# A change to a kernel

A Trainium2 kernel in raw Bass. Each change is traced through the code before it is run; then its result is given, and at the end why.

## The inputs

From the reference program:

~~~python
D_MODEL = 1024
BATCH = 1
SEQ = 1024
DEPTH = 1
PLE_DIM = 256
MLA_HEADS = 4
QK_NOPE_DIM = 128
QK_ROPE_DIM = 64
QK_HEAD_DIM = QK_NOPE_DIM + QK_ROPE_DIM
V_HEAD_DIM = 128
Q_LORA_RANK = 256
KV_LORA_RANK = 128
ROPE_THETA = 10000.0
MLA_WIDTH = MLA_HEADS * V_HEAD_DIM
Q_BLOCK = 128
MLSTM_HEADS = 4
MLSTM_HEAD_DIM = 128
MLSTM_WIDTH = MLSTM_HEADS * MLSTM_HEAD_DIM
CONV_WIDTH = 4
CHUNK = 64
D_MIX = MLA_WIDTH + MLSTM_WIDTH
IN_SIZES = (Q_LORA_RANK, KV_LORA_RANK, QK_ROPE_DIM, MLSTM_WIDTH, MLSTM_WIDTH, MLSTM_WIDTH, MLSTM_WIDTH, MLSTM_HEADS, MLSTM_HEADS)
D_IN = sum(IN_SIZES)
D_FF = ((8 * D_MODEL + 3 * 256 - 1) // (3 * 256)) * 256
EPS = 1e-6
N_MIXERS = 2
POOL_EXPAND = 2
D_POOL = POOL_EXPAND * D_MODEL
POOL_WINDOWS = (2, 4, 8, 16)
N_POOL_GROUPS = len(POOL_WINDOWS)
POOL_GROUP = D_POOL // N_POOL_GROUPS
HEAD_DIM = 64
N_HEADS = D_MODEL // HEAD_DIM
N_KV = 4
HPG = N_HEADS // N_KV
D_ATT = N_HEADS * HEAD_DIM
D_KV = N_KV * HEAD_DIM
N_BRANCH = 3
def setup_inputs(seed=0):
    out = dict(first_inputs(seed))
    for name, value in second_inputs(seed + 1).items():
        if name != "x":
            out[name + "_2"] = value
    return out
def setup_inputs(seed=0):
    import zlib
    import numpy as np
    out = dict(_drawn_inputs(seed))
    spreads = {}
    factors = {'q_norm': 5.979,
     'kv_norm': 3.629,
     'conv_b': 18.407,
     'gate_bias_i': 200.0,
     'ln_g_2': 21.896,
     'ln_b_2': 22.506,
     'pool_scale_2': 73.297,
     'mlstm_norm': 7.061}
    for name, (base, spread) in spreads.items():
        noise = np.random.default_rng([zlib.crc32(name.encode()), seed]).standard_normal(out[name].shape)
        drawn = base * np.exp(spread * noise) if base else spread * noise
        out[name] = __import__('jax').numpy.asarray(drawn.astype(out[name].dtype))
    for name, factor in factors.items():
        out[name] = (out[name] * factor).astype(out[name].dtype)
    return out
~~~

## The kernel

This version passes the check below. Parts that the changes do not touch are left out, as marked.

~~~python
from contextlib import ExitStack
import concourse.bass as bass
from concourse import mybir
F32 = mybir.dt.float32
F32R = mybir.dt.float32r
I32 = mybir.dt.int32
ACT = mybir.ActivationFunctionType
ALU = mybir.AluOpType
AX = mybir.AxisListType
P = 128
S = 1024
D = 1024
HALF = 512
TB = S // P
# ... lines 15 to 34 left out
ALPHA = 2.0 ** 0.25
# ... lines 36 to 39 left out
KB = 1024
# ... lines 41 to 48 left out
        self.sem, self.at = sem, 0
    def mark(self, instruction):
        instruction.then_inc(self.sem, 1)
        self.at = self.at + 1
# ... lines 53 to 57 left out
def build(nc, a, out):
    ctx = ExitStack()
    with ctx:
        def sem(name):
            return ctx.enter_context(nc.semaphore(name))
        Z = 200 * KB + 8000
        ARENA = Z + 15 * KB
        base = 1152
        ctx.enter_context(nc.sbuf_tensor("arena", [P, ARENA // 4], F32))
        def at(name, shape, offset, dt=F32):
            return nc.alloc_sbuf_tensor_at(name, shape, dt, offset=base + offset)
        A, B, C, E, M = 56 * KB, 120 * KB, 152 * KB, 184 * KB, 200 * KB
        SLOT = [0, 16 * KB, 32 * KB, C, C + 16 * KB]
        S2 = SLOT[2]
        w_hi = [at(f"w_hi{s}", [P, 2048], SLOT[s], F32R) for s in range(5)]
        w_lo = [at(f"w_lo{s}", [P, 2048], SLOT[s] + 8 * KB, F32R) for s in range(5)]
# ... lines 74 to 79 left out
        SPARE = M + 2560
        causal = at("causal", [P, P], SPARE)
        cols = at("cols", [P, 304], SPARE + 4224)
# ... lines 83 to 107 left out
        u_hi = at("u_hi", [P, KD, S], A, F32R)
        u_lo = at("u_lo", [P, KD, S], A + 32 * KB, F32R)
# ... lines 110 to 112 left out
        rot = at("rot", [P, S], SPARE)
        c_q = at("c_q", [P, 2, S], S2)
        c_kv = at("c_kv", [P, S], S2 + 8 * KB)
        c_q_hi = at("c_q_hi", [P, 2, S], SLOT[0], F32R)
        c_q_lo = at("c_q_lo", [P, 2, S], S2, F32R)
        c_kv_hi = at("c_kv_hi", [P, S], SLOT[0] + 8 * KB, F32R)
        c_kv_lo = at("c_kv_lo", [P, S], S2 + 8 * KB, F32R)
        k_pe = at("k_pe", [P, S], S2 + 12 * KB)
# ... lines 121 to 138 left out
        wq_hi = at("wq_hi", [P, 2, WQ], SLOT[0] + 12 * KB, F32R)
        wkv_hi = at("wkv_hi", [P, NOPE + VH], SLOT[0] + 12 * KB + 8 * WQ, F32R)
        q_n_hi = at("q_n_hi", [P, S], A, F32R)
        q_n_lo = at("q_n_lo", [P, S], SLOT[1], F32R)
        q_pe = at("q_pe", [P, S], A + 4 * KB)
        q_pe_lo = at("q_pe_lo", [P, S], A + 4 * KB, F32R)
        q_pe_hi = at("q_pe_hi", [P, S], SLOT[1] + 4 * KB, F32R)
        k_n_hi = at("k_n_hi", [P, S], A + 8 * KB, F32R)
        k_n_lo = at("k_n_lo", [P, S], SLOT[1] + 8 * KB, F32R)
        k_pe_hi = at("k_pe_hi", [P, S], A + 36 * KB, F32R)
        k_pe_lo = at("k_pe_lo", [P, S], SLOT[1] + 12 * KB, F32R)
        v_n = at("v_n", [P, TB, P], A + 12 * KB)
        probs = at("probs", [P, 2, S], A + 16 * KB)
        probs_t = at("probs_t", [P, TB, P], A + 24 * KB)
        mq_h = at("mq_h", [P, S], A + 28 * KB)
        mk_h = at("mk_h", [P, S], A + 32 * KB)
        r_b = at("r_b", [P, S], A + 40 * KB)
        h_nat = at("h_nat", [P, TB, P + 1], A + 44 * KB)
        sink = at("sink", [P, P], A + 44 * KB + 4 * TB * (P + 1))
        O1 = A + 49 * KB
# ... lines 159 to 167 left out
        x_blk = at("x_blk", [P, D], SLOT[1])
        h1_blk = at("h1_blk", [P, D], SLOT[1] + 4 * KB)
        f_blk = at("f_blk", [P, D], SLOT[1] + 8 * KB)
        ffn_gain = at("ffn_gain", [P, D], SLOT[1] + 12 * KB)
        post_gain = at("post_gain", [P, D], SPARE)
        f_part = [[(at(f"f_hi{k}{n}", [P, 4, HALF], A + 32 * KB * n + 16 * KB * k, F32R),
                    at(f"f_lo{k}{n}", [P, 4, HALF], A + 32 * KB * n + 16 * KB * k + 8 * KB, F32R))
# ... lines 175 to 177 left out
                 for i, o in enumerate(f_sum_at)]
        f_raw = [at(f"fs_raw{i}", [P, 4, HALF], o + 8 * KB) for i, o in enumerate(f_sum_at)]
        f_raw.append(at("fs_raw3", [P, 4, HALF], C))
        f_sum.append(f_part[0][1])
        f_tmp = at("f_tmp", [P, 4, HALF], C + 16 * KB)
        y = at("y", [P, TB, D], B)
        f_copy = at("f_copy", [P, 4, HALF], C)
        silu_g = at("silu_g", [P, 4, HALF], C + 8 * KB)
        hid = at("hid", [P, 4, HALF], C + 16 * KB)
        raw_w = [stage, at("raw_w1", [P, 2, 1024], SLOT[1])]
        w_sum = [at("w_sum0", [P, 4, HALF], SLOT[1] + 8 * KB), at("w_sum1", [P, 4, HALF], C + 24 * KB)]
        ring_at = [4 * KB * i for i in range(4)] + [S2 + 4 * KB * i for i in range(4)]
        ring = [(at(f"ring_hi{i}", [P, HALF], o, F32R), at(f"ring_lo{i}", [P, HALF], o + 2 * KB, F32R))
                for i, o in enumerate(ring_at)]
        hid_in = [at("hid_in0", [P, 4, HALF], A), at("hid_in1", [P, 4, HALF], A + 24 * KB)]
        hid_hi = [at("hid_hi0", [P, 2, S], E, F32R), at("hid_hi1", [P, 2, S], A + 8 * KB, F32R)]
        hid_lo = [at("hid_lo0", [P, 2, S], E + 8 * KB, F32R), at("hid_lo1", [P, 2, S], A + 16 * KB, F32R)]
        p_nat = at("p_nat", [P, TB, PLE], C)
        p_hi = at("p_hi", [P, 2, S], S2, F32R)
        p_lo = at("p_lo", [P, 2, S], S2 + 8 * KB, F32R)
        junk2 = at("junk2", [P, D], C + 8 * KB)
        h1_in = at("h1_in", [P, TB, D], A + 32 * KB)
        ffn_post_gain = at("ffn_post_gain", [P, D], SPARE)
        pp = at("pp", [P, KD, S], C)
        h2_hi = at("h2_hi", [P, KD, S], A, F32R)
        h2_lo = at("h2_lo", [P, KD, S], A + 32 * KB, F32R)
        sig = at("sig", [P, 2, HALF], S2 + 12 * KB)
# ... lines 205 to 215 stand in the diff
        u_row = [at("u_row0", [P, W1], Z + 8320), at("u_row1", [P, W1], C + 8 * KB + 8 * W1)]
        z_buf = at("z_buf", [P, 4, HALF], C)
        win = at("win", [P, 2, W1], C + 8 * KB)
        y2 = at("y2", [P, TB, D], A + 32 * KB)
        m_in = at("m_in", [P, 4, S], B)
        z_in = at("z_in", [P, 2, 4, HALF], B + 16 * KB)
        m_lo = at("m_lo", [P, 4, S], A, F32R)
        m_hi = at("m_hi", [P, 4, S], A + 16 * KB, F32R)
        g_hi = at("g_hi", [P, 4, S], C, F32R)
        g_lo = at("g_lo", [P, 4, S], C + 16 * KB, F32R)
        gt = at("gt", [P, 2, HALF], Z)
        ln_gain = at("ln_gain", [P, D], E)
        ln_bias = at("ln_bias", [P, D], E + 4 * KB)
        ln_sink = at("ln_sink", [P, D], E + 8 * KB)
        ln_dev = at("ln_dev", [P, 2, D], Z + 4 * KB)
        ps = ctx.enter_context(nc.psum_tensor("ps", [P, 8, HALF], F32))
        psf = ps[:].rearrange("p b n -> p (b n)")
        gate_dram = nc.dram_tensor("gate_rows", [4, HEADS, S], F32, kind="Internal").ap()
        h1_dram = nc.dram_tensor("h1_rows", [S, D], F32, kind="Internal").ap()
        x3_dram = nc.dram_tensor("x3_rows", [S, D], F32, kind="Internal").ap()
        m_dram = nc.dram_tensor("m_rows", [8, P, 2 * S], F32, kind="Internal").ap()
        z_dram = nc.dram_tensor("z_rows", [8, P, 4 * HALF], F32, kind="Internal").ap()
        hid_dram = nc.dram_tensor("hid_rows", [FG, P, 4 * HALF], F32, kind="Internal").ap()
        row_sd = sem("row_sd")
        rows_full = sem("rows_full")
        rows_hi = sem("rows_hi")
        rows_split = sem("rows_split")
# ... lines 243 to 286 left out
        pg_full, sig_ready, x3_ready, x3_hi_ready, x3_split = map(sem, (
            "pg_full", "sig_ready", "x3_ready", "x3_hi_ready", "x3_split"))
        out_full, y2_added, out_tile_used = map(sem, ("out_full", "y2_added", "out_tile_used"))
        xr_full, xr_ready, xr_stored, xr_last = map(sem, ("xr_full", "xr_ready", "xr_stored", "xr_last"))
        xs_ready, xs_hi_ready, xs_split = map(sem, ("xs_ready", "xs_hi_ready", "xs_split"))
        c11_ready, pm_ready, zs_ready, z_stored = map(sem, ("c11_ready", "pm_ready", "zs_ready", "z_stored"))
        m_stored = [sem("m_stored0"), sem("m_stored1")]
        m_back = [sem("m_back0"), sem("m_back1")]
        z_back, y2_in = sem("z_back"), sem("y2_in")
        pm_hi_ready, pm_split = sem("pm_hi_ready"), sem("pm_split")
        grp_full, gt_ready, g_hi_ready, g_split = map(sem, ("grp_full", "gt_ready", "g_hi_ready", "g_split"))
        ln_mean, ln_shift, ln_normed, ln_gained, out_ready, pool_rows_ready, out_stored = map(sem, (
            "ln_mean", "ln_shift", "ln_normed", "ln_gained", "out_ready", "pool_rows_ready", "out_stored"))
        dve_own = Chain(sem("dve_own"))
        act_own = Chain(sem("act_own"))
        T_OUT, T_PLE, T_PG, T_POOL = 10, 14, 15, 19
        def k_rows(w):
            return w.rearrange("(k p) n -> p k n", p=P)
        w_in, w_out, w_gate, w_up, w_down = a["w_in"][0], a["w_out"][0], a["w_gate"][0], a["w_up"][0], a["w_down"][0]
        w_pp, w_pg = a["w_ple_proj"][0], a["w_ple_gate"][0]
        pw_in, pw_grp, pw_out = a["pool_w_in_2"][0], a["pool_w_grp_2"][0], a["pool_w_out_2"][0]
        def half_cols(w, h, c0):
            return k_rows(w)[:, 4 * h:4 * h + 4, bass.ds(c0, 256)]
        def half_rows(w, h, r0):
            return w[bass.ds(r0 + P * h, P), :]
        def wcols(s, k, m):
            c = k * 256 + m * P
            return w_hi[s][:, c:c + P], w_lo[s][:, c:c + P]
        N_QUADS = 2 * FG - 2
        POOL_QUADS = 16
# ... lines 317 to 323 stand in the diff
            return 8 + 7 * q + (4 * FG if isinstance(q, int) and q >= N_QUADS else 0)
        PHASE = (1, 3, 2, 0)
        def pool_col(q):
# ... lines 327 to 333 stand in the diff
            r = 0 if t < 2 else (t - 1) % 2
            return raw_w[r][:, k, :].rearrange("p (k n) -> p k n", k=4)[:, :, c * P:(c + 1) * P]
        def raw_landed(t):
            return 32 if t == 0 else 32 * (t // 2) if t % 2 == 0 else 32 * ((t - 1) // 2 + 2)
        def score_bank(i):
            return 6 * HALF if i < 4 else P if i == 4 else 0
        slot_of = (0, 2, 4, 3)
        def msplit_at(t, e):
            return (1 + t + 2 * e if t < 2 else 2 * t + e + 1)
        def sp_program(sp):
            def load(t, sources):
                for h in range(2):
                    sp.wait_ge(parted[h], t)
                    src, view = sources(h)
                    sp.dma_start(view, src).then_inc(staged[h], 16)
            def cols_tile(w, c0):
                return lambda h: (half_cols(w, h, c0), stage[:, h, :].rearrange("p (k n) -> p k n", k=4))
            def rows_tile(w, r0):
                return lambda h: (half_rows(w, h, r0), stage[:, h, :])
            def x_rows(t):
                sp.dma_start(x_nat[:, t, :], a["x"][0, t * P:(t + 1) * P, :]).then_inc(rows_in[t], 16)
            def column(dst, src):
                sp.dma_start(dst, src, **SMALL).then_inc(cols_in, 16)
            src, view = zip(*(cols_tile(w_in, 0)(h) for h in range(2)))
            for t in range(2):
                x_rows(t)
            for h in range(2):
# ... lines 361 to 475 left out
                rows = h1_dram[2 * b * P:2 * (b + 1) * P, :].rearrange("(t p) n -> p t n", p=P)
                sp.dma_start(h1_in[:, 2 * b:2 * b + 2, :], rows).then_inc(rows_in[b], 16)
            sp.wait_ge(quad_summed, 4 * N_QUADS)
            sp.dma_start(p_nat[:], a["p"][0, 0].rearrange("(t p) c -> p t c", p=P)).then_inc(p_in, 16)
            down_loads(3, 1)
            with sp.Fori(2, 5, 1) as i:
                for e in range(2):
                    down_loads(2 * i + e, e)
            down_loads(FG - 1, 0)
            sp.wait_ge(w_split, 7 * N_QUADS + 8 + 4 * FG - 4)
            load(T_PLE, rows_tile(w_pp, 0))
            def grp_load(g):
                grp = pw_grp.rearrange("g c d -> (g c) d")
                load(T_POOL + 3 * g, lambda h: (
                    grp[GW * PHASE[g] + 256 * h:GW * PHASE[g] + 256 * h + 256, :].rearrange("(k p) n -> p k n", p=P),
                    stage[:, h, :].rearrange("p (k n) -> p k n", k=2)))
            def m_load(g):
                for e in range(2):
                    sp.dma_start(m_in[:, 2 * e:2 * e + 2, :].rearrange("p c n -> p (c n)"), m_dram[2 * g + e]).then_inc(m_back[e], 16)
            def z_load(g):
                for e in range(2):
                    sp.dma_start(z_in[:, e, :, :].rearrange("p b n -> p (b n)"), z_dram[2 * g + e]).then_inc(z_back, 16)
            load(T_PG, cols_tile(w_pg, 0))
            for j in range(1, 4):
                load(T_PG + j, cols_tile(w_pg, 256 * j))
            for h in range(2):
                sp.wait_ge(parted[h], T_POOL)
# ... lines 503 to 514 stand in the diff
                    if q < POOL_QUADS:
                        sp.wait_ge(w_split, blocks_split(N_QUADS + q - 2) + 7)
                        load_raw(q % 2, raw_cols(q % 2, pw_in, pool_col(q)))
                if i == 7:
                    sp.wait_ge(w_split, blocks_split(LAST_Q) + 7)
                    grp_load(0)
                    for c in range(2):
                        sp.wait_ge(m_stored[c], 16 * 2)
                    sp.wait_ge(prod_full, quad_full(LAST_Q, 0))
                    m_load(0)
                for c in range(2):
                    sp.wait_ge(pm_ready, 2 * i + c + 1)
                    sp.dma_start(m_dram[i][:, c * S:(c + 1) * S], u_row[c][:, HALO:W1]).then_inc(m_stored[c], 16)
                if i == 7:
                    sp.wait_ge(z_stored, 16 * 2)
                    sp.wait_ge(prod_full, quad_full(LAST_Q, 4))
                    z_load(0)
                sp.wait_ge(zs_ready, 4 * i + 4)
                sp.dma_start(z_dram[i], z_buf[:].rearrange("p b n -> p (b n)")).then_inc(z_stored, 16)
            def out_load(g, r):
# ... lines 535 to 541 stand in the diff
            out_load(0, 1)
            for c in range(2):
                sp.wait_ge(m_stored[c], 16 * 8)
            sp.wait_ge(z_stored, 16 * 8)
            for g in range(1, GROUPS):
                grp_load(g)
                sp.wait_ge(pm_split, 4 * g)
                m_load(g)
                sp.wait_ge(gt_ready, 8 * g)
                z_load(g)
                out_load(g, 0)
                out_load(g, 1)
            sp.dma_start(ln_gain[:], a["ln_g_2"][0].partition_broadcast(P)).then_inc(gains_in, 16)
            sp.dma_start(ln_bias[:], a["ln_b_2"][0].partition_broadcast(P)).then_inc(gains_in, 16)
            for t in STORE_ORDER:
                earlier = sum(e < t for e in POOL_BIAS)
                if t in POOL_BIAS:
                    sp.wait_ge(pool_rows_ready, earlier + 1)
                else:
                    sp.wait_ge(out_ready, t - earlier + 1)
                sp.dma_start(out[0, t * P:(t + 1) * P, :], y2[:, t, :]).then_inc(out_stored, 16)
            sp.wait_ge(out_stored, 16 * TB)
        def half(n):
            return slice(n * HALF, (n + 1) * HALF)
        def pool_program(pool):
            g = nc.gpsimd
            own = Chain(consts)
# ... lines 569 to 734 left out
            pool.wait_ge(pg_full, 4)
            part(T_PG + 2, 0, landed(T_PG + 2))
            pool.wait_ge(pg_full, 8)
            part(T_PG + 3, 1, landed(T_PG + 3))
            pool.wait_ge(raw_in[0], pool_landed(0))
            pool.wait_ge(pg_full, 12)
            pool.wait_ge(w_summed, 4 * N_QUADS + 4)
            for o in FIRST_ORDER:
                src = wblock(3, o // 6, 0 if o == 0 else 1) if o in (0, 4, 6) else w_sum_first[:, SUM_OF[o], :]
                split_block(o, src)
            pool.wait_ge(xs_split, 3)
# ... lines 746 to 774 left out
        def pe_program(pe):
# ... lines 776 to 891 left out
            def scores(h, s):
# ... lines 893 to 897 left out
                for c0, c1 in ((0, min(edge, (i + 1) * P)), (edge, (i + 1) * P)):
# ... lines 899 to 903 left out
                    for j, (q, k) in enumerate(passes):
                        last = mm(psf[:, o + c0:o + c1], q[:, blk], k[:, cs], start=(j == 0), stop=(j == 5))
                        if j == 0 and c1 == (i + 1) * P:
                            mm(psf[:, o + i * P:o + c1], ident_r[:], causal_r[:], start=False, stop=False)
                last.then_inc(s_full, 1)
            def probs_transposed(h, s):
# ... lines 910 to 914 left out
                for j in range(Q_ORDER[s] + 1):
                    last = tr(psf[:, 1024 + j * P:1024 + (j + 1) * P],
# ... lines 917 to 1017 left out
            def whole_quad(bank0, slot0, order, first):
                for b in order:
# ... lines 1020 to 1026 left out
                    for k in range(KD):
# ... lines 1028 to 1030 left out
                        terms.append((w_h[:, cs], w_l[:, cs], f_h[:, k % 4, :], f_l[:, k % 4, :]))
# ... lines 1032 to 1116 left out
                          w_lo[1][:, k * 1024 + m * P:k * 1024 + (m + 1) * P],
                          p_hi[:, k, ts], p_lo[:, k, ts]) for k in range(2)]
                three(ps[:, j % 4, :], terms).then_inc(pp_full, 1)
                if j in H2_AFTER:
                    h2_transposed(H2_AFTER[j])
            def x3_rows(t):
                b = ROW_BANK[t]
                for k in range(KD):
                    last = tr(ps[:, b + k // 4, (k % 4) * P:(k % 4 + 1) * P], x_raw[:, k, t * P:(t + 1) * P], ident[:])
                last.then_inc(xr_full, 1)
            pe.wait_ge(rows_split, 32 + 2 * TB)
            for i in range(4):
                tile_ready(T_PG + i)
                for j in range(4):
                    b = 4 * (i % 2) + j
                    if i == 0:
                        pe.wait_ge(pp_taken, 12 + j + 1)
                    if i >= 2:
                        pe.wait_ge(sig_ready, 4 * (i - 2) + j + 1)
                    proj_t(b, i % 2, j % 2, j // 2, h2_hi, h2_lo).then_inc(pg_full, 1)
                    if i == 3 and j == 2:
                        pe.wait_ge(sig_ready, 12)
                        pe.wait_ge(x3_ready, 14)
                        x3_rows(0)
                        x3_rows(1)
            pe.wait_ge(sig_ready, 14)
            x3_rows(2)
# ... lines 1144 to 1150 stand in the diff
                    x3_rows(3)
# ... lines 1152 to 1169 stand in the diff
            pe.wait_ge(xr_ready, 8)
            quad(N_QUADS + 1, 4, x_factors)
            for i in range(1, 8):
                q = N_QUADS + 2 * i
                pe.wait_ge(c11_ready, i)
                pe.wait_ge(quad_summed, 4 * q - 4)
                quad(q, 0, x_factors)
                pe.wait_ge(zs_ready, 4 * i)
                pe.wait_ge(quad_summed, 4 * q)
                quad(q + 1, 4, x_factors)
            for g in range(GROUPS):
                n8, n16 = 8 * g, 16 * g
                tile_ready(T_POOL + 3 * g)
                s = (1 + 3 * g) % 2
                if g == 0:
                    pe.wait_ge(c11_ready, 8)
                    pe.wait_ge(quad_summed, 4 * LAST_Q)
                    for k in range(4):
                        pe.wait_ge(pm_split, k + 1)
                        for m in range(4):
                            c = k * 512 + m * P
                            x_h, x_l = m_hi[:, k, 0:HALF], m_lo[:, k, 0:HALF]
                            mm(ps[:, m, :], w_hi[s][:, c:c + P], x_h, start=(k == 0), stop=False)
                            mm(ps[:, m, :], w_hi[s][:, c:c + P], x_l, start=False, stop=False)
                            last = mm(ps[:, m, :], w_lo[s][:, c:c + P], x_h, start=False, stop=(k == 3))
                            if k == 3:
                                last.then_inc(grp_full, 1)
# ... lines 1197 to 1210 left out
                for hf in range(2):
                    for r in range(2):
# ... lines 1213 to 1216 left out
                        for j in range(8 * hf, 8 * hf + 8):
# ... lines 1218 to 1223 left out
                            for k in range(2):
                                ts, c = slice(t * P, (t + 1) * P), k * 1024 + n * HALF
                                terms.append((g_hi[:, 2 * r + k, ts], g_lo[:, 2 * r + k, ts],
# ... lines 1227 to 1232 left out
        def act_program(act):
# ... lines 1234 to 1236 left out
            def x_norm(t):
                act.wait_ge(rows_in[t], 16)
                act_own.do(act, f(junk0[:], x_nat[:, t, :], ACT.Square, accum_out=stat_a[:, t:t + 1]))
                f(stat_b[:, t:t + 1], stat_a[:, t:t + 1], ACT.Sqrt, bias=EPS, scale=1.0 / D).then_inc(row_sd, 1)
# ... lines 1241 to 1243 left out
            for q in range(TB // 2):
                x_norm(2 * q)
                x_norm(2 * q + 1)
                for t in (2 * q, 2 * q + 1):
                    for j in range(2):
                        act.wait_ge(rows_full, 2 * t + j + 1)
                        f(u_hi[:, 4 * j:4 * j + 4, t * P:(t + 1) * P],
                          ps[:, 4 + 2 * (t % 2) + j, :].rearrange("p (k n) -> p k n", k=4),
                          ACT.Copy).then_inc(rows_hi, 1)
            act.wait_ge(rot_ang, 1)
            f(rot[0:64, :], ang[0:64, :], ACT.Sin, scale=0.5).then_inc(rot_sin, 1)
# ... lines 1255 to 1257 left out
            for n in range(2):
                for m in range(2):
                    act.wait_ge(in_full, 2 * n + m + 1)
                    f(c_q[:, m, half(n)], ps[:, 2 * n + m, :], ACT.Copy).then_inc(in_taken, 1)
            for n in range(2):
                act.wait_ge(in_full, 5 + n)
                f(c_kv[:, half(n)], ps[:, 4 + n, :], ACT.Copy).then_inc(in_taken, 1)
            for n in range(2):
                act.wait_ge(in_full, 7 + n)
                b = 6 + n
                f(k_pe[0:64, half(n)], ps[0:64, b, :], ACT.Copy)
                f(k_pe[64:96, half(n)], ps[32:64, b, :], ACT.Copy)
                f(k_pe[96:P, half(n)], ps[0:32, b, :], ACT.Copy)
                f(i_row[:, half(n)], ps[64:64 + HEADS, b, :], ACT.Copy)
                f(f_row[:, half(n)], ps[96:96 + HEADS, b, :], ACT.Copy).then_inc(in_taken, 1)
            act.wait_ge(gates_abs, 1)
            act_own.do(act, f(e_row[:], e_row[:], ACT.Exp, scale=-1.0))
            f(e_row[:], e_row[:], ACT.Ln, bias=1.0).then_inc(gates_log, 1)
            act.wait_ge(kpe_prod, 1)
            f(k_tmp[0:64, :], k_pe[64:P, :], ACT.Copy).then_inc(kpe_shift, 1)
            def raw_rows(c):
                for n in range(2):
# ... lines 1280 to 1283 left out
                    f(raw[:, c % 2, CONV - 1 + n * HALF:CONV - 1 + (n + 1) * HALF], ps[:, q % 8, :],
                      ACT.Copy).then_inc(in_taken, 1)
# ... lines 1286 to 1291 left out
            act_own.do(act, f(e_row[:], m_row[:], ACT.Exp, scale=-1.0))
# ... lines 1293 to 1295 left out
            f(k_pe[64:P, :], k_pe[0:64, :], ACT.Copy).then_inc(act_head, 1)
# ... lines 1297 to 1301 left out
            for j in range(4):
# ... lines 1303 to 1305 left out
                f(sd[:, half(j % 2)], ps[:, j, :], ACT.Sqrt, bias=EPS, scale=1.0 / width).then_inc(in_taken, 1)
            act.wait_ge(gates_spilled, 64)
            for q in range(28, 36):
                act.wait_ge(in_full, q + 1)
                t, c = 2 * (q % 4), 2 * P * ((q - 28) // 4)
                f(m_v[:, t:t + 2, c:c + 2 * P], ps[:, q % 8, :].rearrange("p (t n) -> p t n", t=2),
                  ACT.Copy).then_inc(in_taken, 1)
# ... lines 1313 to 1320 left out
            def head_copies(h, first=False):
# ... lines 1322 to 1324 left out
                f(mq_h[:], m_qk[:, bass.ds(h, 1), :], ACT.Copy).then_inc(mqkv_ready, 1)
                f(mk_h[:], m_qk[:, bass.ds(h + 4, 1), :], ACT.Copy, scale=MH_SCALE).then_inc(mqkv_ready, 1)
            def copy_values(h, first=False):
                if not first:
                    act.wait_ge(cn_full, 8 * h)
                f(vo[:, :, 0:P], m_v[:, :, bass.ds(h * P, P)], ACT.Copy).then_inc(mqkv_ready, 1)
            def take_queries(h):
                for j in (0, 1):
                    act.wait_ge(up_full, 8 * h + j + 1)
                    f(q_n_hi[:, half(j)], ps[:, j, :], ACT.Copy, scale=QK_SCALE).then_inc(up_taken, 1)
            def take_keys_values(h):
                for j in (0, 1):
                    act.wait_ge(up_full, 8 * h + j + 5)
                    f(k_n_hi[:, half(j)], ps[:, (7, 4)[j], :], ACT.Copy).then_inc(up_taken, 1)
                for j in (0, 1):
                    act.wait_ge(up_full, 8 * h + j + 7)
                    f(v_n[:, 4 * j:4 * j + 4, :], ps[:, 2 + j, :].rearrange("p (t n) -> p t n", t=4),
                      ACT.Copy).then_inc(up_taken, 1)
            def take_chunk_rows(h):
                for j in range(2):
                    act.wait_ge(mk_full, 2 * h + j + 1)
                    f(k_nat[:, 4 * j:4 * j + 4, :], ps[:, j, :].rearrange("p (t n) -> p t n", t=4),
                      ACT.Copy).then_inc(mk_nat, 1)
            def take_probs_t(h, s):
# ... lines 1349 to 1352 left out
                f(probs_t[:, 0:i + 1, :], psf[:, 1024:1024 + (i + 1) * P].rearrange("p (t n) -> p t n", n=P),
                  ACT.Copy).then_inc(pt_taken, 1)
            def take_out(h, s):
                i = Q_ORDER[s]
                act.wait_ge(o_full, 8 * h + s + 1)
                f(mix[:, bass.ds(h, 1), i * P:(i + 1) * P], ps[:, 4, 0:P], ACT.Copy).then_inc(o_taken, 1)
# ... lines 1359 to 1367 left out
            def head_steps(h):
                chunk_weights(h, 0)
                for s in range(TB):
# ... lines 1371 to 1374 left out
                    f(k_w[:, w, :], k_nat[:, s, :], ACT.Copy, scale=d_t[:, w, P - 1:P]).then_inc(kw_ready, 1)
# ... lines 1376 to 1381 left out
                    f(probs[:, w, 0:(i + 1) * P], psf[:, o:o + (i + 1) * P], ACT.Exp, bias=neg_max[:, i:i + 1],
# ... lines 1383 to 1389 left out
            def finish_head(h):
                act.wait_ge(hvar_ready, h + 1)
                f(sd8, var8, ACT.Sqrt, bias=EPS, scale=1.0 / P).then_inc(act_head, 1)
# ... lines 1393 to 1418 left out
            def take_f(t):
                for j in range(2):
                    act.wait_ge(rows_full, 16 + 2 * t + j + 1)
                    f(f_part[j][t // 4][0][:, :, (t % 4) * P:(t % 4 + 1) * P],
                      ps[:, 4 + 2 * (t % 2) + j, :].rearrange("p (k n) -> p k n", k=4),
                      ACT.Copy).then_inc(rows_hi, 1)
            for t in range(TB):
# ... lines 1426 to 1430 left out
                act_own.do(act, f(h1_blk[:], psf[:, b * HALF:(b + 2) * HALF], ACT.Square,
                                  accum_out=stat_a[:, t:t + 1]))
                f(stat_b[:, t:t + 1], stat_a[:, t:t + 1], ACT.Sqrt, bias=EPS, scale=1.0 / D).then_inc(sd1_ready, 1)
# ... lines 1434 to 1437 left out
                f(stat_d[:, t:t + 1], stat_c[:, t:t + 1], ACT.Sqrt, bias=EPS, scale=1.0 / D).then_inc(sd2_ready, 1)
# ... lines 1439 to 1441 left out
            for k in range(4):
                act.wait_ge(fs_raw, 3 * k + 3)
                for i in (1, 0, 2):
                    f(f_sum[i][0][:, k, :], f_raw[i][:, k, :], ACT.Copy).then_inc(fs_hi_ready, 1)
# ... lines 1446 to 1449 left out
            f(f_sum[3][0][:], f_raw[3][:], ACT.Copy).then_inc(fs_hi_ready, 1)
            def copy_products(q, bank0, copies):
                for j, o in enumerate((0, 2, 3)):
                    act.wait_ge(prod_full, quad_full(q, o))
                    f(copies[:, j, :], ps[:, bank0 + bank_of[o], :], ACT.Copy).then_inc(prod_copied, 1)
            def silu_quad(q, bank0, dst, done):
                act.wait_ge(quad_summed, 4 * q + 2)
                f(dst[:, 3, :], dst[:, 3, :], ACT.Silu).then_inc(done, 1)
                act.wait_ge(prod_full, quad_full(q, 4))
                f(dst[:, 0, :], ps[:, bank0, :], ACT.Silu).then_inc(done, 1)
                for j, b in enumerate((2, 1)):
                    act.wait_ge(quad_summed, 4 * q + 3 + j)
                    f(dst[:, b, :], dst[:, b, :], ACT.Silu).then_inc(done, 1)
# ... lines 1463 to 1478 left out
            def hid_part(j, r):
                for b in range(4):
                    f(hid_hi[r][:, b % 2, half(b // 2)], hid_in[r][:, b, :], ACT.Copy).then_inc(hid_hi_ready, 1)
# ... lines 1482 to 1494 left out
            def h2_norm(t):
                act.wait_ge(y_added, 16 * FG - 16 + 2 * t + 2)
                act_own.do(act, f(junk2[:], y[:, t, :], ACT.Square, accum_out=stat_a[:, t:t + 1]))
                f(stat_b[:, t:t + 1], stat_a[:, t:t + 1], ACT.Sqrt, bias=EPS, scale=1.0 / D).then_inc(row_sd, 1)
            def h2_part(t):
                for j in range(2):
                    act.wait_ge(rows_full, 32 + 2 * t + j + 1)
                    f(h2_hi[:, 4 * j:4 * j + 4, t * P:(t + 1) * P],
                      ps[:, 4 + 2 * (t % 2) + j, :].rearrange("p (k n) -> p k n", k=4),
                      ACT.Copy).then_inc(rows_hi, 1)
            for t in range(TB - 1):
                h2_norm(t)
            for j in range(4):
                act.wait_ge(pt2_full, j + 1)
                f(p_hi[:, j // 2, half(j % 2)], ps[:, j, :], ACT.Copy).then_inc(p_hi_ready, 1)
            h2_norm(TB - 1)
            h2_part(0)
            h2_part(1)
            act.wait_ge(down_full, 16 * FG)
            for j in range(16):
                act.wait_ge(pp_full, j + 1)
                f(pp[:, j // 2, half(j % 2)], ps[:, j % 4, :], ACT.Copy).then_inc(pp_taken, 1)
                if j in H2_AFTER:
                    h2_part(H2_AFTER[j])
            act.wait_ge(rows_ready, 16 + TB)
            def x3_part(j):
                act.wait_ge(x3_ready, j + 1)
                m, n = 2 * (j // 4) + j % 2, (j // 2) % 2
# ... lines 1523 to 1563 stand in the diff
                if g:
                    act.wait_ge(grp_full, 8 * g)
                for k in range(4):
                    if k % 2 == 0:
                        act.wait_ge(m_back[k // 2], 16 * g + 16)
                    f(m_hi[:, k, :], m_in[:, k, :], ACT.Copy).then_inc(pm_hi_ready, 1)
            for i in range(8):
# ... lines 1571 to 1577 stand in the diff
                    act.wait_ge(m_stored[0], 16 * i)
                act.wait_ge(prod_full, quad_full(q, 4))
                f(u_row[0][:, HALO:HALO + HALF], ps[:, 0, :], ACT.Copy).then_inc(c11_ready, 1)
                act.wait_ge(quad_summed, 4 * q + 2)
                copy_products(q + 1, 4, x_copy)
                if i:
                    act.wait_ge(z_stored, 16 * i)
                if i == 7:
                    pool_rows_hi(0)
                silu_quad(q + 1, 4, z_buf, zs_ready)
            for g in range(GROUPS):
                for j in range(8):
                    act.wait_ge(gt_ready, 8 * g + j + 1)
                    if g and j == 0:
                        act.wait_ge(out_full, 16 * g)
                    elif j == 0:
                        act.wait_ge(m_stored[1], 16 * 8)
                        act.wait_ge(z_stored, 16 * 8)
                    f(g_hi[:, j % 4, half(j // 4)], gt[:, j % 2, :], ACT.Copy).then_inc(g_hi_ready, 1)
                if g + 1 < GROUPS:
                    pool_rows_hi(g + 1)
            for t in range(TB):
                act.wait_ge(ln_mean, t + 1)
                act_own.do(act, f(ln_sink[:], y2[:, t, :], ACT.Square, bias=neg_mean[:, t:t + 1],
                                  accum_out=stat_a[:, t:t + 1]))
                f(stat_b[:, t:t + 1], stat_a[:, t:t + 1], ACT.Sqrt, bias=LN_EPS, scale=1.0 / D).then_inc(row_sd, 1)
                if t < TB - LN_LAST:
                    act.wait_ge(ln_shift, t + 1)
                    f(y2[:, t, :], y2[:, t, :], ACT.Identity, bias=shift[:, t:t + 1],
                      scale=stat_c[:, t:t + 1]).then_inc(ln_normed, 1)
        def dve_program(dve):
# ... lines 1609 to 1724 left out
            def row_maxima(h, s):
# ... lines 1726 to 1728 left out
                v.tensor_reduce(neg_max[:, i:i + 1], psf[:, o:o + (i + 1) * P], AX.X, ALU.max, negate=True).then_inc(nm_ready, 1)
# ... lines 1730 to 1770 left out
            def norm_head(h):
# ... lines 1772 to 1774 left out
                scale = h_scale.rearrange("p (t n) -> p t n", n=1).to_broadcast([P, TB, P])
                v.tensor_tensor(h_nat[:, :, 0:P], h_nat[:, :, 0:P], scale, ALU.mult).then_inc(hs_ready, 1)
# ... lines 1777 to 1815 left out
            for t in range(TB):
# ... lines 1817 to 1819 left out
                v.scalar_tensor_tensor(h1_blk[:], psf[:, b * HALF:(b + 2) * HALF], stat_e[:, t:t + 1], post_gain[:],
# ... lines 1821 to 1965 left out
            def x3_low(j):
                i, m, n = X3_SPLIT.index(j), 2 * (j // 4) + j % 2, (j // 2) % 2
                dve.wait_ge(x3_hi_ready, i + 1)
                x_h, x_l = x_part[m // 4, n]
                v.tensor_tensor(x_l[:, m % 4, :], x_raw[:, m, half(n)], x_h[:, m % 4, :].bitcast(F32),
                                ALU.subtract).then_inc(x3_split, 1)
            for j in range(16):
                if j == 12:
                    dve.wait_ge(raw_in[0], pool_landed(0))
                    block_sums(N_QUADS, w_sum_first, 3)
                m, n = 2 * (j // 4) + j % 2, (j // 2) % 2
                o = (slice(None), m, half(n))
                dve.wait_ge(sig_ready, j + 1)
                own.do(dve, v.tensor_tensor(x_raw[o], sig[:, j % 2, :], x_raw[o], ALU.mult))
                own.do(dve, v.tensor_tensor(x_raw[o], x_raw[o], h2_lo[o].bitcast(F32), ALU.add))
                v.tensor_tensor(x_raw[o], x_raw[o], h2_hi[o].bitcast(F32), ALU.add).then_inc(x3_ready, 1)
                if j - 1 in X3_SPLIT:
                    x3_low(j - 1)
            dve.wait_ge(pg_full, 16)
            dve.wait_ge(x3_ready, 16)
            def x_sums(i, k):
                if i == 0:
                    ins = v.tensor_tensor(xs_raw[0][:, k, :], x_raw[:, k, half(1)], x_raw[:, k, half(0)], ALU.subtract)
                elif i == 1:
                    ins = v.tensor_tensor(xs_raw[1][:, k, :], x_raw[:, 4 + k, half(1)], xs_raw[0][:, k, :], ALU.subtract)
                elif i == 2:
                    ins = v.tensor_tensor(xs_raw[2][:, k, :], x_raw[:, 4 + k, half(1)], x_raw[:, k, half(1)], ALU.subtract)
# ... lines 1993 to 2022 stand in the diff
                width, src, reach = WINDOWS[PHASE[i // 2]], u_row[c], 1
                for step in range(PHASE[i // 2] + 1):
                    dst = win[:, (step + c * (PHASE[i // 2] + 1)) % 2, :]
                    own.do(dve, v.tensor_tensor(dst[:, reach * 2 - 1:W1], src[:, reach * 2 - 1:W1],
                                                src[:, reach - 1:W1 - reach], ALU.add))
                    src, reach = dst, reach * 2
                first = slice(HALO, HALO + width)
                own.do(dve, v.scalar_tensor_tensor(src[:, first], src[:, first], float(width), inv_count[:, 0:width],
                                                   ALU.mult, ALU.mult))
                v.scalar_tensor_tensor(u_row[c][:, HALO:W1], src[:, HALO:W1], 1.0 / width, u_row[c][:, HALO:W1],
                                       ALU.mult, ALU.subtract).then_inc(pm_ready, 1)
            def pool_rows_lo(g, k):
                dve.wait_ge(pm_hi_ready, 4 * g + k + 1)
                v.tensor_tensor(m_lo[:, k, :], m_in[:, k, :], m_hi[:, k, :].bitcast(F32), ALU.subtract).then_inc(pm_split, 1)
            def first_rows_lo():
                for k in range(4):
                    pool_rows_lo(0, k)
            rows = [u_row[b % 2][:, HALO + HALF * (b // 2):HALO + HALF * (b // 2 + 1)] for b in range(4)]
            for i in range(8):
                q = N_QUADS + 2 * i
                if i:
                    for c in range(2):
                        dve.wait_ge(m_stored[c], 16 * i)
                quad_sums(q, 0, x_copy, rows, None if i == 7 else lambda: pool_sums(2 * i + 2))
                dve.wait_ge(c11_ready, i + 1)
                dve.wait_ge(quad_summed, 4 * q + 4)
                window_rows(i, 0)
# ... lines 2050 to 2156 left out
~~~

## The check

Each version is built for the chip and then run in the instruction-level simulator with its race detector on. The run must end, and the outputs must be finite and agree with the reference within bounds. A version can fail by a data race, a semaphore race, a deadlock, NaN or inf, wrong values, a read of memory that it has not written, or a refusal by the build. The simulator fills memory that was never written with NaN and refuses most reads of bytes that still belong to an earlier tile.

## Change 1, to the kernel above

~~~diff
--- before.py
+++ after.py
@@ -205,11 +205,13 @@
         x_raw = pp
         x_part = {(k, n): (at(f"x_hi{k}{n}", [P, 4, HALF], o, F32R), at(f"x_lo{k}{n}", [P, 4, HALF], o + 8 * KB, F32R))
                   for (k, n), o in (((0, 0), B), ((1, 0), B + 16 * KB), ((1, 1), E))}
-        x_sum = [(at(f"xs_hi{i}", [P, 4, HALF], A + 16 * KB * i, F32R),
-                  at(f"xs_lo{i}", [P, 4, HALF], A + 16 * KB * i + 8 * KB, F32R)) for i in range(4)]
-        xs_raw = [at(f"xs_raw{i}", [P, 4, HALF], A + 16 * KB * i + 8 * KB) for i in range(4)]
+        xs_at = [A + 16 * KB * i for i in range(4)]
+        xs_raw = [at(f"xs_raw{i}", [P, 4, HALF], xs_at[i] + 8 * KB) for i in range(3)]
+        xs_raw.append(xs_raw[1])
+        x_sum = [(at(f"xs_hi{i}", [P, 4, HALF], xs_at[i], F32R),
+                  at(f"xs_lo{i}", [P, 4, HALF], xs_at[(0, 3, 2, 1)[i]] + 8 * KB, F32R)) for i in range(4)]
         x_row = [at(f"x_row{i}", [P, D], o) for i, o in enumerate(
-            (SPARE, Z + 8320, SLOT[1], SLOT[1] + 4 * KB, SLOT[1] + 8 * KB, SLOT[1] + 12 * KB))]
+            (SPARE, Z + 8320, SLOT[1] + 8 * KB, SLOT[1] + 12 * KB, S2 + 12 * KB))]
         w_sum_first = at("w_sum_first", [P, 4, HALF], Z)
         x_copy = at("x_copy", [P, 4, HALF], Z)
         W1 = HALO + S
@@ -317,7 +319,7 @@
         LAST_Q = N_QUADS + POOL_QUADS - 1
         ORDER = (0, 1, 2, 3, 4, 5, 6)
         bank_of = (0, 1, 2, 3, 0, 2, 3)
-        FIRST_ORDER = (0, 4, 1, 2, 3, 5, 6)
+        FIRST_ORDER = (0, 4, 1, 2, 5, 3, 6)
         def quad_full(q, o):
             return 7 * q + (FIRST_ORDER.index(o) if isinstance(q, int) and q == N_QUADS else o) + 1
         def blocks_split(q):
@@ -327,7 +329,6 @@
             return GW * PHASE[q // 4] + 256 * (q // 2 % 2) + DP * (q % 2)
         def pool_landed(q):
             return 32 * ((17, 16)[q % 2] + q // 2 + 1)
-        SUM_ORDER = (0, 1, 3, 2)
         ROW_BANK = (0, 2, 4, 6, 4, 6, 2, 4)
         X3_SPLIT = [j for j in range(16) if not (j < 8 and j % 4 >= 2)]
         def wblock(t, c, k):
@@ -503,12 +504,12 @@
             load_raw(0, raw_cols(0, pw_in, pool_col(0)))
             def x3_store(t, done):
                 sp.wait_ge(xr_ready, t + 1)
-                sp.dma_start(x3_dram[t * P:(t + 1) * P, :], x_row[t % 6][:]).then_inc(done, 16)
-            for t in range(6):
+                sp.dma_start(x3_dram[t * P:(t + 1) * P, :], x_row[t % 5][:]).then_inc(done, 16)
+            for t in range(3):
                 x3_store(t, xr_stored)
-            sp.wait_ge(xr_stored, 16 * 6)
+            sp.wait_ge(pg_full, 16)
             load_raw(1, raw_cols(1, pw_in, pool_col(1)))
-            for t in range(6, TB):
+            for t in range(3, TB):
                 x3_store(t, xr_last)
             for i in range(8):
                 for q in (2 * i + 2, 2 * i + 3):
@@ -535,7 +536,7 @@
                 load(T_POOL + 3 * g + 1 + r, rows_tile(pw_out, GW * PHASE[g] + 256 * r))
             sp.wait_ge(prod_full, quad_full(LAST_Q, 6))
             out_load(0, 0)
-            sp.wait_ge(xr_last, 32)
+            sp.wait_ge(xr_last, 80)
             for b in range(4):
                 rows = x3_dram[2 * b * P:2 * (b + 1) * P, :].rearrange("(t p) n -> p t n", p=P)
                 sp.dma_start(y2[:, 2 * b:2 * b + 2, :], rows).then_inc(y2_in, 16)
@@ -1144,7 +1145,7 @@
             x_factors = (x_part[0, 0], x_sum[1], x_sum[0], x_sum[2], x_part[1, 0], x_part[1, 1], x_sum[3])
             def x_sums(o):
                 if o == 0:
-                    pe.wait_ge(x3_split, 11)
+                    pe.wait_ge(x3_split, 4)
                     pe.wait_ge(xr_ready, 1)
                 if o == 4:
                     pe.wait_ge(sig_ready, 16)
@@ -1152,18 +1153,19 @@
                     pe.wait_ge(x3_ready, 16)
                     pe.wait_ge(xr_ready, 3)
                     x3_rows(4)
+                    pe.wait_ge(x3_split, 10)
                 if o == 1:
                     for t in (5, 6, 7):
                         pe.wait_ge(xr_ready, t - 1)
                         x3_rows(t)
-                if o in (1, 2):
-                    pe.wait_ge(xs_split, o)
+                    pe.wait_ge(xs_split, 1)
                 if o == 2:
                     pe.wait_ge(xr_ready, 7)
+                    pe.wait_ge(xs_split, 2)
+                if o == 5:
+                    pe.wait_ge(x3_split, 12)
                 if o == 3:
                     pe.wait_ge(xs_split, 3)
-                if o == 5:
-                    pe.wait_ge(x3_split, 12)
                 if o == 6:
                     pe.wait_ge(xs_split, 4)
             quad(N_QUADS, 0, x_factors, FIRST_ORDER, x_sums)
@@ -1523,41 +1525,42 @@
                 f(x_part[m // 4, n][0][:, m % 4, :], x_raw[:, m, half(n)], ACT.Copy).then_inc(x3_hi_ready, 1)
             def take_row(t):
                 act.wait_ge(xr_full, t + 1)
-                if t == 6:
-                    act.wait_ge(xr_stored, 16 * 6)
+                if t == 4:
+                    act.wait_ge(x3_ready, 16)
+                if t == 5:
+                    act.wait_ge(xr_stored, 16 * 3)
                 b = ROW_BANK[t]
-                f(x_row[t % 6][:], psf[:, b * HALF:(b + 2) * HALF], ACT.Copy, scale=ALPHA).then_inc(xr_ready, 1)
+                f(x_row[t % 5][:], psf[:, b * HALF:(b + 2) * HALF], ACT.Copy, scale=ALPHA).then_inc(xr_ready, 1)
             for j in range(16):
                 act.wait_ge(pg_full, j + 1)
                 if j >= 2:
                     act.wait_ge(x3_ready, j - 1)
-                if j == 15:
-                    take_row(0)
-                    take_row(1)
                 f(sig[:, j % 2, :], ps[:, j % 8, :], ACT.Sigmoid).then_inc(sig_ready, 1)
                 if j in X3_SPLIT and j < 15:
                     x3_part(j)
+            take_row(0)
+            take_row(1)
             take_row(2)
-            def x_sum_hi(j):
-                i = SUM_ORDER[j]
+            def x_sum_hi(i):
                 for k in range(4):
-                    act.wait_ge(xs_ready, 4 * j + k + 1)
+                    act.wait_ge(xs_ready, 4 * i + k + 1)
                     f(x_sum[i][0][:, k, :], xs_raw[i][:, k, :], ACT.Copy).then_inc(xs_hi_ready, 1)
             act.wait_ge(w_split, blocks_split(N_QUADS) + 7)
             act.wait_ge(prod_full, quad_full(N_QUADS, 0))
             f(x_copy[:, 0, :], ps[:, 0, :], ACT.Copy).then_inc(prod_copied, 1)
             take_row(3)
             take_row(4)
+            x3_part(15)
             x_sum_hi(0)
             x_sum_hi(1)
             take_row(5)
             take_row(6)
             take_row(7)
             x_sum_hi(2)
-            x3_part(15)
-            x_sum_hi(3)
             def later_copies(q, bank0):
                 for j, o in ((1, 2), (2, 3)):
+                    if o == 3:
+                        x_sum_hi(3)
                     act.wait_ge(prod_full, quad_full(q, o))
                     f(x_copy[:, j, :], ps[:, bank0 + o, :], ACT.Copy).then_inc(prod_copied, 1)
             def pool_rows_hi(g):
@@ -1571,7 +1574,7 @@
                 q = N_QUADS + 2 * i
                 if i == 0:
                     later_copies(q, 0)
-                    act.wait_ge(xr_last, 32)
+                    act.wait_ge(xr_last, 80)
                 else:
                     act.wait_ge(quad_summed, 4 * q - 2)
                     copy_products(q, 0, x_copy)
@@ -1993,30 +1996,28 @@
                 else:
                     ins = v.tensor_tensor(xs_raw[3][:, k, :], x_raw[:, 4 + k, half(0)], xs_raw[1][:, k, :], ALU.subtract)
                 ins.then_inc(xs_ready, 1)
-            for j in range(3):
-                if j:
-                    dve.wait_ge(xs_ready, 4 * j)
+            def x_sum_lo(i):
+                dve.wait_ge(xs_hi_ready, 4 * i + 4)
+                v.tensor_tensor(x_sum[i][1][:], xs_raw[i][:], x_sum[i][0][:].bitcast(F32), ALU.subtract).then_inc(xs_split, 1)
+            for i in range(2):
+                dve.wait_ge(xs_ready, 4 * i)
                 for k in range(4):
-                    x_sums(SUM_ORDER[j], k)
-            def x_sum_lo(j):
-                i = SUM_ORDER[j]
-                dve.wait_ge(xs_hi_ready, 4 * j + 4)
-                v.tensor_tensor(x_sum[i][1][:], xs_raw[i][:], x_sum[i][0][:].bitcast(F32), ALU.subtract).then_inc(xs_split, 1)
-            dve.wait_ge(xs_ready, 12)
+                    x_sums(i, k)
+            x3_low(15)
             x_sum_lo(1)
             x_sum_lo(0)
             for k in range(4):
                 x_sums(2, k)
-            dve.wait_ge(xs_ready, 16)
+            x_sum_lo(2)
+            dve.wait_ge(xs_split, 1)
+            for k in range(4):
+                x_sums(3, k)
             x_sum_lo(3)
-            x_sum_lo(2)
-            x3_low(15)
             def pool_sums(q):
                 dve.wait_ge(raw_in[q % 2], pool_landed(q))
                 block_sums(N_QUADS + q, w_sum[q % 2], 3 - q % 2)
-            dve.wait_ge(xr_full, TB)
             pool_sums(1)
-            dve.wait_ge(xr_last, 32)
+            dve.wait_ge(xr_last, 80)
             for c in range(2):
                 own.do(dve, v.memset(u_row[c][:, 0:HALO], 0.0))
             def window_rows(i, c):
~~~

### Trace

1. The diff, hunk by hunk.
 - Layout: `xs_raw[3]` becomes `xs_raw[1]`. The low halves of `x_sum[1]` and `x_sum[3]` swap places. `x_row` falls from six tiles to five, the last at `S2 + 12 * KB`.
 - `FIRST_ORDER` becomes (0,4,1,2,5,3,6), and `SUM_ORDER` goes.
 - SP: three stores on `xr_stored`, then `pg_full` 16 before `load_raw(1)`, then five stores on `xr_last`. The y2 load waits for 80.
 - PE: thresholds of `x3_split` and `xs_split` in `x_sums(o)`.
 - ACT: `take_row` moves and waits, `x3_part(15)` earlier, `x_sum_hi(3)` inside `later_copies`, `xr_last` 80.
 - DVE: order of sums and low parts, `xs_split` 1 before sum 3, the `xr_full` wait removed, `xr_last` 80.

2. Bytes of the sums. Each part is 4*512*4 = 8 KB. High parts: A, A+16K, A+32K, A+48K. Low parts through `(0, 3, 2, 1)[i]`: `x_sum[0]` A+8K, `x_sum[1]` A+56K, `x_sum[2]` A+40K, `x_sum[3]` A+24K. Raw: A+8K, A+24K, A+40K, and sum 3 at A+24K again. The eight final parts are disjoint.

3. Is raw 1 still needed when sum 3 overwrites it? ACT's `x_sum_hi(1)` reads it and brings `xs_hi_ready` to 8. DVE's `x_sum_lo(1)` waits for 8, reads it and gives the first `xs_split`. DVE waits `xs_split` 1 before `x_sums(3, k)`, which reads and writes the same elements. `x_sum_hi(3)` waits `xs_ready` 13 to 16, and `x_sum_lo(3)` waits `xs_hi_ready` 16. Closed by those waits.

4. Row tiles. Rows 0 to 4 use tiles 0 to 4, and rows 5, 6, 7 use tiles 0, 1, 2. `take_row(5)` waits `xr_stored` 48, which is all of rows 0, 1, 2, so the full count is required. `xr_last` gets five stores, 80, matching all three waits. Tile 4 (44K to 48K) lies on `sig`; `take_row(4)` waits `x3_ready` 16, after DVE's last `sig` read. Tiles 2 and 3 (24K to 32K) lie on `w_lo[1]`, read until `pg_full` 16; ACT waits for that at j = 15. Tile 4 also lies on `ring[7]`; the Pool lines that pick ring slots are left out, so nothing is concluded there.

5. `load_raw(1)` writes 16K to 24K, which is `w_hi[1]`. No row tile is there now, and `pg_full` 16 ends PE's reads of slot 1. Closed.

6. PE thresholds. `X3_SPLIT` is 0,1,4,5,8,...,15. Block 0 uses `x_part[0, 0]`, from j = 0,1,4,5: count 4. Block 4 uses `x_part[1, 0]`, from 8,9,12,13: count 10. Block 5 uses `x_part[1, 1]`, whose last is 15: count 12. `xs_split` rises in the order 1, 0, 2, 3, and blocks 1, 2, 3, 6 use `x_sum[1]`, `[0]`, `[2]`, `[3]` at counts 1, 2, 3, 4. They agree.

7. Can the first quad lock? ACT takes rows 0 to 2, copies product 0, takes 3 and 4, then `x3_part(15)`, highs 0 and 1, rows 5 to 7, high 2. PE issues row 3 and row 4 before block 4, and rows 5, 6, 7 before block 1 with `xr_ready` 4, 5, 6. Each count comes from a row ACT can already take. DVE's low 2 needs high 2, which precedes product 2's copy. ACT then copies product 2, does high 3 (raw 3 needs only `xs_split` 1), and copies product 3; block 6 waits `xs_split` 4. No cycle in the printed lines.

8. The removed `dve.wait_ge(xr_full, TB)` guarded `pool_sums(1)`, which writes `w_sum[1]` at C+24K, the last two k of `x_raw`. DVE now waits `xs_hi_ready` 12 in `x_sum_lo(2)`. ACT gives that after `take_row(7)`, which waited `xr_full` 8. The transposes are therefore finished. Closed.

9. Row banks: row 6 fills banks 2 and 3, and block 2 (bank 2) waits `xr_ready` 7. Row 7 fills 4 and 5, and `quad(N_QUADS + 1, 4, ...)` waits `xr_ready` 8. Closed.

10. Who next writes the A region while the factors are live? `x_factors` serves all 16 pool quads. `m_hi` is `[P, 4, S]` at A+16K, 4 KB per k: k = 0,1 cover A+16K to A+24K and k = 2,3 cover A+24K to A+32K. `m_lo` covers A to A+16K. By step 2, k = 2,3 now land on the low part of `x_sum[3]`, factor of block 6. Before the change they landed on the low part of `x_sum[1]`, factor of block 1.

11. Is `m_hi` written only after block 6 of the last quad? `N_QUADS` = 20 and `LAST_Q` = 35. At i = 7 ACT has q = 34 and runs `copy_products(q + 1, 4, x_copy)`, which waits `prod_full` for blocks 0, 2, 3 of quad 35. It then waits `z_stored` 112 and calls `pool_rows_hi(0)`. With g = 0 the `grp_full` wait is skipped, leaving only `m_back[0]` and `m_back[1]` at 16.

12. Does `m_back` carry the order? SP issues `m_load(0)` after `prod_full` at `quad_full(LAST_Q, 0)`, `m_stored` 32 and the `w_split` of the last quad. That is product 0, not 6. SP's `quad_full(LAST_Q, 6)` wait comes later, before `out_load(0, 0)`, and ACT does not depend on it there. ACT's `silu_quad(q + 1, ...)` follows `pool_rows_hi(0)`.

13. PE on quad 35 uses `ORDER`, so it runs 0,1,2,3,4,5,6. When ACT has seen product 3, blocks 4, 5 and 6 are still to come. Block 6 reads `x_sum[3][1]` at A+24K to A+32K as its moving low operand. ACT writes `m_hi[:, 2, :]` and `m_hi[:, 3, :]` to the same bytes with no semaphore from block 6. `m_lo` overlaps only `x_sum[0]` (block 2), which ACT has seen finished, and the y2 loads at A+32K wait for block 6. The low part of `x_sum[3]` is thus the one exposed.

14. Forecast: the first quad's reshuffle holds in the printed lines. The swap of low parts puts a factor of block 6 under `m_hi`, whose write is ordered only after block 3 of quad 35. That missing order exists on every schedule, and the race detector should report PE's read against ACT's write. Wrong values could follow, but the race is met first.

Verdict before the run: it fails with a data race (chance of passing: 5 in 100).

### Result

The version failed with a data race.

~~~text
RaceCondition: Single-core race (core 0)
WRITE(m_hi_227) without proper synchronization with prior op READ(xs_lo3_211) which is PE instruction #7662, but this WRITE is only synchronized with PE instructions through #7636.
Prior Instruction I-8221 :  PE Matmult out=[dt.float32@ps_set+3584:[[4096, 128], [1, 512]]] in=[dt.float32r@xs_lo3_211_set:[[2048, 128], [1, 512]], dt.float32r@ring_hi6_175_set:[[512, 128], [1, 128]]] start_tensor_calc=False stop_tensor_calc=False tile_size=(128, 128) tile_position=(0, 0) 
Current Instruction I-10919 : ACT Activation wait:S[m_back1]>=16 out=[dt.float32r@m_hi_227_set+2048:[[4096, 128], [1, 1024]]] in=[dt.float32@m_in_224_set+2048:[[4096, 128], [1, 1024]], 0, 1, 0] func=ActivationFunctionType.Copy  update:S[pm_hi_ready]++1
~~~

## Trying a fix

Step 13 found it: `xs_lo3` is block 6's operand, PE #7662; ACT's `m_hi` write at element 2048, A+24K, is ordered only through #7636. The layout must keep block 6's factor off `m_hi`; sharing raw 1 and raw 3 at A+56K does so without a wait.

~~~diff
--- before.py
+++ after.py
@@ -207,8 +207,8 @@
                   for (k, n), o in (((0, 0), B), ((1, 0), B + 16 * KB), ((1, 1), E))}
         xs_at = [A + 16 * KB * i for i in range(4)]
-        xs_raw = [at(f"xs_raw{i}", [P, 4, HALF], xs_at[i] + 8 * KB) for i in range(3)]
+        xs_raw = [at(f"xs_raw{i}", [P, 4, HALF], xs_at[(0, 3, 2)[i]] + 8 * KB) for i in range(3)]
         xs_raw.append(xs_raw[1])
         x_sum = [(at(f"xs_hi{i}", [P, 4, HALF], xs_at[i], F32R),
-                  at(f"xs_lo{i}", [P, 4, HALF], xs_at[(0, 3, 2, 1)[i]] + 8 * KB, F32R)) for i in range(4)]
+                  at(f"xs_lo{i}", [P, 4, HALF], xs_at[i] + 8 * KB, F32R)) for i in range(4)]
         x_row = [at(f"x_row{i}", [P, D], o) for i, o in enumerate(
             (SPARE, Z + 8320, SLOT[1] + 8 * KB, SLOT[1] + 12 * KB, S2 + 12 * KB))]
~~~

`m_hi` now covers only `x_sum[1]`, last read by block 1, which precedes the product 3 that ACT has seen. Raw 1 and raw 3 still share 8 KB, with low 3 in place there and low 1 apart. A+56K held `h2_lo`, whose reads end at `pg_full` 16 and `x3_ready` 16, before the sums. No count changes and no space is added. A second fault after quad 35, hidden by the first, is the remaining risk, and a small one. Chance of passing: 88 in 100.

The patched version passed the check.

The pass confirms the address fault and finds no second one behind it in the simulator; the patched version was not run on a chip. The patch cures the fault by layout alone. It adds no wait, and raw 1 and raw 3 still share one buffer. The layout is not the only means of ordering the write: an ACT wait on `prod_full` for `quad_full(LAST_Q, 6)` before k = 2 in `pool_rows_hi(0)` would put it after block 6. That was not tried, and whether it could lock rests on lines of PE's quads and DVE's sums that are left out.

## Why change 1 failed

A wait on one product covers the operands read up to its block and no later one. ACT's last such wait before `pool_rows_hi(0)` comes from `copy_products` and is for block 3. Before the change everything under `m_hi` belonged to block 1, so that wait was enough.

The Trainium skill's architecture overview says engines run in parallel unless a semaphore joins them, so a chip could read overwritten factors (not run).

The trace in hindsight. The forecast was right. Steps 10 to 13 decided it. Step 7 has one false phrase, "raw 3 needs only `xs_split` 1": DVE issues `x_sums(3, k)` after `x_sum_lo(2)`, which waits `xs_hi_ready` 12. ACT's `x_sum_hi(2)` comes earlier, so its finding of no cycle stands. Step 11's "`N_QUADS` = 20" rests on `FG`, whose definition is left out. The patched version, which alters only where raw 1, raw 3 and the low parts of `x_sum[1]` and `x_sum[3]` lie, settles for the check the open `ring[7]` doubt of step 4 and the orders of steps 4 to 9.

To carry over. When a change swaps the addresses of operands read by an ordered series of matmuls, check each later buffer placed over them against the last block that reads those bytes, since a wait on an earlier product covers only the operands used up to it.
